# A change to a kernel

A Trainium2 kernel in Tile. Each change is traced through the code before it is run; then its result is given, and at the end why.

## The inputs

From the reference program:

~~~python
D_MODEL = 1024
BATCH = 1
SEQ = 512
DEPTH = 1
HEAD_DIM = 64
NA_HEADS = 8
NB_HEADS = 8
NB_KV_HEADS = 2
GRID_W = 64
NA_KH_MAX = 8
NA_KW = 16
WIN = 128
BLOCK = 128
ROPE_THETA = 10000.0
D_FF = 2816
EPS = 1e-6
WIDTH_A = NA_HEADS * HEAD_DIM
WIDTH_BQ = NB_HEADS * HEAD_DIM
WIDTH_BKV = NB_KV_HEADS * HEAD_DIM
D_IN = 3 * WIDTH_A + WIDTH_BQ + 2 * WIDTH_BKV + 2 * D_MODEL
SPLITS = (WIDTH_A, 2 * WIDTH_A, 3 * WIDTH_A,
          3 * WIDTH_A + WIDTH_BQ,
          3 * WIDTH_A + WIDTH_BQ + WIDTH_BKV,
          3 * WIDTH_A + WIDTH_BQ + 2 * WIDTH_BKV,
          3 * WIDTH_A + WIDTH_BQ + 2 * WIDTH_BKV + D_MODEL)
DEPTH_2 = 2
N_MIXERS = 2
CONV_K = 4
M_INNER = 2 * D_MODEL
M_HEADS = 4
M_DV = M_INNER // M_HEADS
M_DK = M_DV // 2
M_CHUNK = 64
R_WIDTH = 3 * D_MODEL // 2
R_BLOCKS = 8
R_BS = R_WIDTH // R_BLOCKS
LRU_C = 8.0
N_A = (DEPTH_2 + 1) // 2
N_B = DEPTH_2 // 2
_drawn_inputs = setup_inputs
def setup_inputs(seed=0):
    out = dict(first_inputs(seed))
    for name, value in second_inputs(seed + 1).items():
        if name != "x":
            out[name + "_2"] = value
    return out
def setup_inputs(seed=0):
    import zlib
    import numpy as np
    out = dict(_drawn_inputs(seed))
    spreads = {}
    factors = {'ffn1_norm': 3.975,
     'mix_norm': 8.0,
     'na_rpb': 5.038,
     'sink_logit': 8.0,
     'ffn2_norm': 4.755,
     'm_conv_b_2': 3.162,
     'm_b_i_2': 64.0,
     'm_skip_2': 3.59,
     'r_b_a_2': 55.734,
     'r_b_x_2': 29.102,
     'm_norm_w_2': 3.101}
    for name, (base, spread) in spreads.items():
        noise = np.random.default_rng([zlib.crc32(name.encode()), seed]).standard_normal(out[name].shape)
        drawn = base * np.exp(spread * noise) if base else spread * noise
        out[name] = __import__('jax').numpy.asarray(drawn.astype(out[name].dtype))
    for name, factor in factors.items():
        out[name] = (out[name] * factor).astype(out[name].dtype)
    return out
~~~

## The kernel

This version passes the check below. Parts that the changes do not touch are left out, as marked.

~~~python
from contextlib import ExitStack
import concourse.bass as bass
import concourse.tile as tile
from concourse import mybir
from concourse.masks import make_identity
from concourse._compat import with_exitstack
F32 = mybir.dt.float32
F32R = mybir.dt.float32r
AF = mybir.ActivationFunctionType
ALU = mybir.AluOpType
PSUM = bass.MemoryType.PSUM
P = 128
T = 512
D = 1024
KD = D // P
FF = 2816
KF = FF // P
EPS = 1e-6
NEG = -1e30
BIG = 3e38
WU = 1024
BOOST = 75
EVAC = 100
VEC = {}
_n = 0
for _name, _w in (
    ("g1", 8), ("gm", 8), ("g2", 8), ("gf", 8), ("l0", 8), ("l1", 8), ("fin", 8),
    ("mcw", 64), ("mcb", 16), ("mnw", 16), ("msk", 16),
    ("rcw", 48), ("rcb", 12), ("rba", 12), ("rbx", 12), ("lam", 12),
    ("sink", 8), ("bi", 1), ("bf", 1),
):
    VEC[_name] = (_n, _w)
    _n += _w
NVEC = _n
PAD = 478
@with_exitstack
def kernel_body(ctx: ExitStack, tc: tile.TileContext, a, out):
    nc = tc.nc
    V, S, G, PE = nc.vector, nc.scalar, nc.gpsimd, nc.tensor
    cp = ctx.enter_context(tc.tile_pool(name="cp", bufs=1))
    op = ctx.enter_context(tc.tile_pool(name="op", bufs=1))
    ap = ctx.enter_context(tc.tile_pool(name="ap", bufs=40))
    wp = ctx.enter_context(tc.tile_pool(name="wp", bufs=5))
    sp = ctx.enter_context(tc.tile_pool(name="sp", bufs=32))
    hp = ctx.enter_context(tc.tile_pool(name="hp", bufs=KD))
    rp = ctx.enter_context(tc.tile_pool(name="rp", bufs=2))
    xp = ctx.enter_context(tc.tile_pool(name="xp", bufs=18))
    vp = ctx.enter_context(tc.tile_pool(name="vp", bufs=5))
    pp = ctx.enter_context(tc.tile_pool(name="pp", bufs=4, space=PSUM))
    qp = ctx.enter_context(tc.tile_pool(name="qp", bufs=4, space=PSUM))
    def act_tile(dt=F32):
        return ap.tile([P, T], dt, tag="act", name="act")
    def bank():
        return pp.tile([P, T], F32, tag="bank", name="bank")
    def ctile(dt=F32):
        return xp.tile([P, T], dt, tag="chain", name="chain")
    def cbank():
        return qp.tile([P, T], F32, tag="cbank", name="cbank")
    def small(n):
        return sp.tile([P, 16], F32, tag="small", name="small")[:, :n]
    def f(t):
        return t.bitcast(F32)
    vec = cp.tile([P, NVEC + PAD], F32, tag="vec", name="vec")
    S.dma_start(vec[:, :NVEC], a["vec"])
    def vc(name, i=0, n=None):
        o, w = VEC[name]
        return vec[:, o + i : o + i + (1 if n is None else n)]
    ident = cp.tile([P, P], F32, tag="ident", name="ident")
    make_identity(nc, ident)
    ones = op.tile([P, T], F32, tag="ones", name="ones")
    V.memset(ones, 1.0)
    warm = cp.tile([P, 1], F32, tag="warm", name="warm")
    S.activation(warm, ones[:, :1], AF.Tanh)
    mhalf = cp.tile([P, 16], F32, tag="mhalf", name="mhalf")
    G.memset(mhalf, -0.5)
    def wload(src, cols=WU):
        with tc.high_priority(offset=BOOST):
            raw = wp.tile([P, WU], F32, tag="raw", name="raw", bufs=3)
            nc.sync.dma_start(raw[:, :cols], src)
            hi = wp.tile([P, WU], F32R, tag="hi", name="hi")
            S.copy(hi[:, :cols], raw[:, :cols])
            lo = wp.tile([P, WU], F32R, tag="lo", name="lo")
            V.tensor_tensor(lo[:, :cols], raw[:, :cols], f(hi[:, :cols]), op=ALU.subtract)
        return hi, lo
    with tc.high_priority(offset=1000):
        first = [wload(a["gu1"][0])]
    h = []
    for k in range(KD):
        t = hp.tile([P, T], F32, tag="h", name="h")
        with tc.high_priority(offset=1000):
            nc.sync.dma_start(t, a["xT"][k * P : (k + 1) * P, :])
        h.append(t)
    def mm3(ps, st, mv, start, stop):
        PE.matmul(ps, st[0], mv[0], start=start, stop=False)
        PE.matmul(ps, st[0], mv[1], start=False, stop=False)
        PE.matmul(ps, st[1], mv[0], start=False, stop=stop)
    def cut(pair, sl):
        return pair[0][:, sl], pair[1][:, sl]
    def split(x, mk=act_tile):
        hi = mk(F32R)
        S.copy(hi, x)
        lo = mk(F32R)
        V.tensor_tensor(lo, x, f(hi), op=ALU.subtract)
        return hi, lo
    def rowcol(t):
        return t.rearrange("p (r c) -> p r c", c=64)
    def colrow(t):
        return t.rearrange("p (c r) -> p r c", r=8)
    def operand(x, gain, perm=False):
        xs = []
        for k in range(KD):
            hi, lo = act_tile(F32R), act_tile(F32R)
            xi, hv, lv = (rowcol(x[k]), colrow(hi), colrow(lo)) if perm else (x[k], hi, lo)
            with tc.high_priority(offset=200):
                S.activation(hv, xi, AF.Copy, scale=gain[:, k : k + 1])
                V.scalar_tensor_tensor(lv, xi, gain[:, k : k + 1], f(hv), op0=ALU.mult, op1=ALU.subtract)
            xs.append((hi, lo))
        return xs
    def group(w, xs, ps=None, start=True, stop=True, base=0):
        if ps is None:
            ps = bank()
        n = len(xs)
        for k in range(n):
            c = (base + k) * P
            mm3(ps, cut(w, slice(c, c + P)), xs[k], start and k == 0, stop and k == n - 1)
        return ps
    def sumsq(x, perm=False, gain=None, fuse=False):
        acc = None
        for k in range(KD):
            sq = ctile()
            S.activation(sq, x[k], AF.Square, scale=1.0 if gain is None else gain[:, k : k + 1])
            if k == KD - 1:
                if fuse:
                    break
                t = ctile() if perm else sq
                v = (colrow(t), rowcol(sq), rowcol(acc)) if perm else (t, sq, acc)
                V.tensor_tensor(*v, op=ALU.add)
                sq = t
            elif k:
                V.tensor_tensor(sq, sq, acc, op=ALU.add)
            acc = sq
        ps = cbank()
        for b in range(4):
            c = slice(b * P, (b + 1) * P)
            PE.matmul(ps[:, b : b + 1], acc[:, c], ones[:, :1], start=True, stop=not fuse)
            if fuse:
                PE.matmul(ps[:, b : b + 1], sq[:, c], ones[:, :1], start=False, stop=True)
        return ps[:, :4]
    def rstd(ms):
        rs = small(4)
        V.tensor_scalar(rs, ms, 1.0 / D, EPS, op0=ALU.mult, op1=ALU.add)
        G.tensor_tensor(rs, rs, mhalf[:, :4], op=ALU.pow)
        return rs
    def rows(rs):
        ps = cbank()
        for b in range(4):
            PE.transpose(ps[:, b * P : (b + 1) * P], rs[:, b : b + 1].to_broadcast([P, P]), ident)
        rb = rp.tile([P, T], F32, tag="rb", name="rb")
        V.tensor_copy(rb, ps)
        return rb
    def stats(x, perm=False):
        rs = rstd(sumsq(x, perm))
        return rs, rows(rs)
    def silu2(ps, rb):
        g = act_tile()
        with tc.high_priority(offset=EVAC):
            V.tensor_tensor(g, ps, rb, op=ALU.mult)
        th = act_tile()
        S.activation(th, g, AF.Tanh, scale=0.5)
        s = act_tile()
        V.scalar_tensor_tensor(s, th, 1.0, g, op0=ALU.add, op1=ALU.mult)
        return s
    def ffn(x, gain, gu, dn, pre=None):
        xs = operand(x, gain)
        pre = pre or [wload(gu[0])]
        pre = [group(pre[n] if n < len(pre) else wload(gu[n]), xs, (bank if n < 2 else cbank)()) for n in range(4)]
        _, rb = stats(x)
        for k0 in range(0, KF, 8):
            k1 = min(KF, k0 + 8)
            pr = []
            for j in range(k0, k1):
                pg, pu = pre[2 * j : 2 * j + 2] if j < 2 else [group(wload(gu[2 * j + i]), xs) for i in range(2)]
                s = silu2(pg, rb)
                u = act_tile()
                with tc.high_priority(offset=EVAC):
                    V.tensor_tensor(u, pu, rb, op=ALU.mult)
                V.tensor_tensor(u, u, s, op=ALU.mult)
                pr.append(split(u))
            for o in range(KD):
                w = wload(dn[o][:, k0 * P : k1 * P], (k1 - k0) * P)
                ps = group(w, pr)
                with tc.high_priority(offset=EVAC):
                    V.scalar_tensor_tensor(x[o], ps, 0.25, x[o], op0=ALU.mult, op1=ALU.add)
    ffn(h, vc("g1", 0, 8), a["gu1"], a["dn1"], first)
    def mixer(x):
        xs = operand(x, vc("gm", 0, 8), perm=True)
        win = a["win"]
        pre = [group(wload(win[4 * (n % 2) + n // 2]), xs, (bank if n < 2 else cbank)()) for n in range(4)]
        rs, rb = stats(x, perm=True)
        def q_group(i):
            ps = pre[2 * i] if i < 2 else group(wload(win[i]), xs)
            t = act_tile()
            with tc.high_priority(offset=EVAC):
                V.scalar_tensor_tensor(t, ps, 0.125, rb, op0=ALU.mult, op1=ALU.mult)
            return t
        def k_group(i):
            ps = pre[2 * i + 1] if i < 2 else group(wload(win[4 + i]), xs)
            t = act_tile()
            with tc.high_priority(offset=EVAC):
                V.tensor_tensor(t, ps, rb, op=ALU.mult)
            return t
        def v_groups():
            vps = [bank() for _ in range(4)]
            for kk in range(4):
                w = wload(win[8 + kk])
                for b in range(4):
                    for j in range(2):
                        k = 2 * kk + j
                        mm3(vps[b], cut(xs[k], slice(b * P, b * P + P)), cut(w, slice(j * T, (j + 1) * T)),
                            k == 0, k == KD - 1)
            for b in range(4):
                t = vp.tile([P, T + 32], F32, tag="v", name="v")
                with tc.high_priority(offset=EVAC):
                    S.activation(t[:, :T], vps[b], AF.Copy, scale=rs[:, b : b + 1])
                va.append(t)
        rope_t = {}
        def rope_tables():
            for i in range(2):
                t = act_tile()
                S.dma_start(t, a["rope"][i])
                rope_t[i] = t
        def rope(ps, scale):
            t = act_tile()
            with tc.high_priority(offset=EVAC):
                V.scalar_tensor_tensor(rowcol(t), colrow(ps), scale, colrow(rb), op0=ALU.mult, op1=ALU.mult)
            r = act_tile()
            for q in range(4):
                s = q ^ 1
                nc.sync.dma_start(r[32 * q : 32 * q + 32, :], t[32 * s : 32 * s + 32, :])
            V.tensor_tensor(t, t, rope_t[0], op=ALU.mult)
            V.tensor_tensor(r, r, rope_t[1], op=ALU.mult)
            V.tensor_tensor(t, t, r, op=ALU.add)
            return t
        def kb_group():
            rope_tables()
            bk.append(rope(group(wload(win[16]), xs), 1.0))
        def qb_group(i):
            bq.append(rope(group(wload(win[12 + i]), xs), 0.125))
        def vb_group():
            ps = group(wload(win[17]), xs)
            t = act_tile()
            with tc.high_priority(offset=EVAC):
                V.tensor_tensor(rowcol(t), colrow(ps), colrow(rb), op=ALU.mult)
            pv = bank()
            for b in range(4):
                PE.transpose(pv[:, b * P : (b + 1) * P], t[:, b * P : (b + 1) * P], ident)
            vb = act_tile()
            S.copy(vb, pv)
            bv.append(vb)
        def gate(i):
            ps = group(wload(win[i]), xs)
            g = act_tile()
            with tc.high_priority(offset=EVAC):
                V.tensor_tensor(g, ps, rb, op=ALU.mult)
            S.activation(g, g, AF.Tanh, scale=0.5)
            return g
        def branch(br, o2, gts, y):
            w = wload(br[o2])
            for j in range(2):
                ps = group(w, y, base=4 * j)
                g = gts[2 * o2 + j]
                with tc.high_priority(offset=EVAC):
                    V.scalar_tensor_tensor(g, g, 1.0, ps, op0=ALU.add, op1=ALU.mult)
        def softmax(ps, n, e, bt, nm, sm, i, init):
            sx = ctile()
            V.tensor_tensor_reduce(sx[:, :n], ps, bt, scale=-1.0, scalar=init, op0=ALU.add, op1=ALU.min,
                                   accum_out=nm[:, i : i + 1])
            S.activation(e, sx[:, :n], AF.Exp, bias=nm[:, i : i + 1], scale=-1.0, accum_out=sm[:, i : i + 1])
        qc, kc, va, bk, bq, bv, ga, gb, ya, yb = ([] for _ in range(10))
        bias = {}
        def bias_tile(i):
            if i not in bias:
                bias[i] = ctile()
                S.dma_start(bias[i], a["bias"][i])
        def na_scores(i, hf):
            bias_tile(i)
            if hf:
                bias_tile(4 + i // 2)
            wid = (256, 256) if hf == 0 else (256, 128)
            pss = [cbank() for _ in range(2)]
            ros = [slice(64 * e, 64 * e + 64) for e in range(2)]
            for j in range(2):
                b = 2 * hf + j
                for e, ro in enumerate(ros):
                    pj = pss[e][:, 256 * j : 256 * j + wid[j]]
                    if b < 3:
                        PE.matmul(pj, qc[i][ro, 64 + 128 * b : 192 + 128 * b], kc[i][ro, 128 * b : 128 * b + 256],
                                  start=True, stop=True)
                    else:
                        PE.matmul(pj[0:64], qc[i][ro, 0:64], kc[i][ro, 0:128], start=True, stop=True)
                        PE.matmul(pj[64:128], qc[i][ro, 448:512], kc[i][ro, 384:512], start=True, stop=True)
            pms = []
            for e, ps in enumerate(pss):
                nm, sm, rc = small(2), small(2), small(2)
                pm = ctile()
                for j in range(2):
                    if 2 * hf + j < 3:
                        bt = bias[i][:, e * 256 : e * 256 + 256]
                    else:
                        bt = bias[4 + i // 2][:, (2 * (i % 2) + e) * 128 : (2 * (i % 2) + e) * 128 + 128]
                    c = slice(256 * j, 256 * j + wid[j])
                    softmax(ps[:, c], wid[j], pm[:, c], bt, nm, sm, j, BIG)
                V.reciprocal(rc, sm)
                for j in range(2):
                    c = slice(256 * j, 256 * j + wid[j])
                    V.tensor_scalar(pm[:, c], pm[:, c], rc[:, j : j + 1], None, op0=ALU.mult)
                pms.append(pm)
            return pms, sum(wid)
        def na_values(i, hf, po, pms, tot):
            ptcs = []
            for e, pm in enumerate(pms):
                pt = (cbank, bank)[e]()
                for c in range(0, tot, P):
                    PE.transpose(pt[:, c : c + P], pm[:, c : c + P], ident)
                ptc = ctile()
                S.copy(ptc[:, :tot], pt[:, :tot])
                ptcs.append(ptc)
            for j in range(2):
                b = 2 * hf + j
                for kb in range(2):
                    for e, ptc in enumerate(ptcs):
                        ro = slice(64 * e, 64 * e + 64)
                        hd = slice((2 * i + e) * 64, (2 * i + e) * 64 + 64)
                        if b < 3:
                            c = 256 * j + kb * P
                            PE.matmul(po[ro, 64 + 128 * b : 192 + 128 * b], va[b + kb][:, hd], ptc[:, c : c + P],
                                      start=kb == 0, stop=kb == 1)
                        elif kb == 0:
                            PE.matmul(po[ro, 0:64], va[0][:, hd], ptc[:, 256:320], start=True, stop=True)
                        else:
                            PE.matmul(po[ro, 448:512], va[3][:, hd], ptc[:, 320:384], start=True, stop=True)
        mask, nsink = [], []
        def gqa_consts():
            m = ctile()
            G.memset(m[:, :384], 0.0)
            G.affine_select(m[:, 0:128], m[:, 0:128], pattern=[[1, 128]], compare_op=ALU.is_ge, fill=NEG,
                            base=0, channel_multiplier=-1)
            G.affine_select(m[:, 256:384], m[:, 256:384], pattern=[[-1, 128]], compare_op=ALU.is_ge, fill=NEG,
                            base=0, channel_multiplier=1)
            mask.append(m)
            t = cp.tile([P, 8], F32, tag="nsink", name="nsink")
            V.tensor_scalar(t, vc("sink", 0, 8), -1.0, None, op0=ALU.mult)
            nsink.append(t)
        def gqa_scores(nb, fills):
            b0, b1 = max(0, nb - 1), min(4, nb + 2)
            n = (b1 - b0) * P
            mo = (b0 - nb + 1) * P
            ros = [slice(64 * g, 64 * g + 64) for g in range(2)]
            nms, sms = ([small(4) for _ in range(2)] for _ in range(2))
            es = ([], [])
            for i in range(4):
                pss = [cbank() for _ in range(2)]
                for ps, ro in zip(pss, ros):
                    PE.matmul(ps[:, :n], bq[i][ro, nb * P : nb * P + P], bk[0][ro, b0 * P : b1 * P],
                              start=True, stop=True)
                for g, ps in enumerate(pss):
                    e = ctile()
                    softmax(ps[:, :n], n, e[:, :n], mask[0][:, mo : mo + n], nms[g], sms[g], i,
                            nsink[0][:, 4 * g + i : 4 * g + i + 1])
# ... lines 370 to 381 left out
        def gqa_values(nb, po, es):
            b0, b1 = max(0, nb - 1), min(4, nb + 2)
            for kb in range(b0, b1):
                ptcs = []
# ... lines 386 to 396 left out
        def gqa_out(nb, po):
            if not yb:
                yb.extend((act_tile(F32R), act_tile(F32R)) for _ in range(4))
            for i in range(4):
                hv, lv = (colrow(z)[:, 2 * nb : 2 * nb + 2, :] for z in yb[i])
                pi = rowcol(po)[:, 2 * i : 2 * i + 2, :]
                S.copy(hv, pi)
                V.tensor_tensor(lv, pi, f(hv), op=ALU.subtract)
        def add_gate(lst, i):
            lst.append(gate(i))
# ... lines 407 to 418 left out
        def fills(n=1):
            for _ in range(n):
                if fill:
                    fill.pop()()
        its = [(i, hf) for i in range(4) for hf in range(2)]
# ... lines 424 to 449 left out
        mg = []
        for o in range(KD):
            V.tensor_tensor(ga[o], ga[o], gb[o], op=ALU.add)
            mg.append(split(ga[o]))
        for o in range(KD):
            ps = group(wload(a["wout"][o]), mg)
            with tc.high_priority(offset=EVAC):
                V.scalar_tensor_tensor(rowcol(x[o]), colrow(ps), 0.5, rowcol(x[o]), op0=ALU.mult, op1=ALU.add)
    mixer(h)
    ffn(h, vc("g2", 0, 8), a["gu2"], a["dn2"])
    def mlstm(x):
        g0 = small(8)
        V.tensor_tensor(g0, vc("gf", 0, 8), vc("l0", 0, 8), op=ALU.mult)
        xs = operand(x, g0)
        psf = group(wload(a["mif"]), xs, cbank())
        pre = [group(wload(a["mh"][0][j]), xs) for j in range(2)]
        s1 = sumsq(x)
        s2 = sumsq(x, gain=vc("gf", 0, 8))
        rs1 = rstd(s1)
        ms = small(4)
        V.tensor_tensor(ms, rs1, rs1, op=ALU.mult)
        V.tensor_tensor(ms, ms, s2, op=ALU.mult)
        rs = rstd(ms)
        V.tensor_tensor(rs, rs, rs1, op=ALU.mult)
        rsh = small(4)
        V.tensor_scalar(rsh, rs, 0.5, None, op0=ALU.mult)
        rb = rows(rs)
        nwh = cp.tile([P, 16], F32, tag="nwh", name="nwh")
        V.tensor_scalar(nwh, vc("mnw", 0, 16), 0.5, None, op0=ALU.mult)
        skq = cp.tile([P, 16], F32, tag="skq", name="skq")
        V.tensor_scalar(skq, vc("msk", 0, 16), 0.25, None, op0=ALU.mult)
        R = slice(0, 4)
        gT, em, cT = (cp.tile([P, 16], F32, tag=n, name=n) for n in ("gT", "em", "cT"))
        def row():
            return ctile()[R, :]
        def gate_rows():
            it, ft = row(), row()
            V.tensor_tensor(it, psf[0:4, :], rb[0:4, :], op=ALU.mult)
            V.tensor_scalar(it, it, vc("bi")[R], None, op0=ALU.add)
            V.tensor_tensor(ft, psf[32:36, :], rb[32:36, :], op=ALU.mult)
            V.tensor_scalar(ft, ft, vc("bf")[R], None, op0=ALU.add)
            ps = cbank()
            for b in range(4):
                PE.transpose(ps[:, 4 * b : 4 * b + 4], ft[:, b * P : (b + 1) * P], ident[R, R])
            fT, t = small(16), small(16)
            V.tensor_copy(fT, ps[:, :16])
            V.scalar_tensor_tensor(t, fT, -1.0, fT, op0=ALU.mult, op1=ALU.max)
            S.activation(t, t, AF.Exp, scale=-1.0)
            l = log1p(t, lambda: small(16))
            V.scalar_tensor_tensor(fT, fT, 0.0, l, op0=ALU.min, op1=ALU.subtract)
            ps = cbank()
            for b in range(4):
                PE.transpose(ps[R, b * P : (b + 1) * P], fT[:, 4 * b : 4 * b + 4], ident)
            ct, gt, cm = row(), row(), row()
            V.tensor_tensor_scan(ct, ones[R, :], ps[R, :], 0.0, op0=ALU.mult, op1=ALU.add)
            V.tensor_tensor(gt, it, ct, op=ALU.subtract)
            V.tensor_tensor_scan(cm, ones[R, :], gt, 0.0, op0=ALU.mult, op1=ALU.max)
            V.tensor_tensor(ct, ct, cm, op=ALU.add)
            ps = cbank()
            for i, t in enumerate((gt, ct, cm)):
                for b in range(4):
                    c = 16 * i + 4 * b
                    PE.transpose(ps[:, c : c + 4], t[:, b * P : (b + 1) * P], ident[R, R])
            V.tensor_copy(gT, ps[:, 0:16])
            S.activation(em, ps[:, 16:32], AF.Exp, scale=-1.0)
            V.tensor_copy(cT, ps[:, 32:48])
        def residual():
            rb1 = rows(rs1)
            for k in range(KD):
                V.scalar_tensor_tensor(x[k], x[k], vc("gf", k), rb1, op0=ALU.mult, op1=ALU.mult)
        st = [dict() for _ in range(4)]
        def z_proj(hd):
            st[hd]["z2"] = [silu2(group(wload(a["mh"][hd][4 + j]), xs), rb) for j in range(4)]
        def x_proj(hd):
            xm, xr = [], []
            for j in range(4):
                ps = pre.pop(0) if pre else group(wload(a["mh"][hd][j]), xs)
                t = act_tile()
                with tc.high_priority(offset=EVAC):
                    V.tensor_tensor(t, ps, rb, op=ALU.mult)
                xm.append(split(t))
                xr.append(t)
            st[hd].update(xm=xm, xr=xr)
        def x_conv(hd):
            xc2, xcs = [], []
            for j, t in enumerate(st[hd].pop("xr")):
                c = conv(t, "mcw", 16, "mcb", 4 * hd + j)
                th = act_tile()
                S.activation(th, c, AF.Tanh, scale=0.5)
                V.scalar_tensor_tensor(c, th, 1.0, c, op0=ALU.add, op1=ALU.mult)
                xc2.append(c)
                xcs.append(split(c))
            st[hd].update(xc2=xc2, xcs=xcs)
        def v_proj(hd):
            xm = st[hd].pop("xm")
            vps = [bank() for _ in range(4)]
            for kk in range(2):
                w = wload(a["mh"][hd][14 + kk])
                for b in range(4):
                    for j in range(2):
                        k = 2 * kk + j
                        mm3(vps[b], cut(xm[k], slice(b * P, b * P + P)), cut(w, slice(j * T, (j + 1) * T)),
                            k == 0, k == 3)
            vt = []
            for b in range(4):
                hi = vp.tile([P, T + 32], F32R, tag="v", name="v")
                lo = act_tile(F32R)
                with tc.high_priority(offset=EVAC):
                    S.copy(hi[:, :T], vps[b])
                    V.tensor_tensor(lo, vps[b], f(hi[:, :T]), op=ALU.subtract)
                G.memset(hi[:, T : T + 2].bitcast(F32), 1.0)
                vt.append((hi, lo))
            st[hd]["v"] = vt
        def qk_proj(hd):
            xcs = st[hd].pop("xcs")
            qk = []
            for i in range(2):
                w = wload(a["mh"][hd][12 + i])
                w3 = tuple(z.rearrange("p (k m) -> p k m", k=4) for z in w)
                for m in range(2):
                    ps = bank()
                    for k in range(4):
                        mm3(ps, tuple(z[:, k, m * P : (m + 1) * P] for z in w3), xcs[k], k == 0, k == 3)
                    t = act_tile()
                    with tc.high_priority(offset=EVAC):
                        S.activation(t, ps, AF.Copy, scale=(1.0 / 32, 0.5)[i])
                    qk.append(t)
            st[hd]["qk"] = qk
        def o_proj(hd):
            ops = [bank() for _ in range(4)]
            for kk in range(4):
                w = wload(a["mh"][hd][8 + kk])
                for b in range(4):
                    for j in range(2):
                        k = 2 * kk + j
                        mm3(ops[b], cut(xs[k], slice(b * P, b * P + P)), cut(w, slice(j * T, (j + 1) * T)),
                            k == 0, k == KD - 1)
            ot = []
            for b in range(4):
                t = ctile()
                with tc.high_priority(offset=EVAC):
                    S.activation(t, ops[b], AF.Tanh, scale=rsh[:, b : b + 1])
                ot.append(t)
            st[hd]["o"] = ot
        def scores(hd):
            qk = st[hd].pop("qk")
            ps = cbank()
            for b in range(4):
                c = 4 * b + hd
                PE.transpose(ps[:, b * P : (b + 1) * P], cT[:, c : c + 1].to_broadcast([P, P]), ident)
            cb = ctile()
            V.tensor_copy(cb, ps)
            sm = []
            for s in range(4):
                n = T - s * P
                ps = cbank()
                for k in range(2):
                    PE.matmul(ps[:, :n], qk[2 + k][:, s * P : s * P + P], qk[k][:, s * P :], start=k == 0, stop=k == 1)
                e = ctile()
                V.tensor_scalar(e[:, :n], cb[:, s * P :], gT[:, 4 * s + hd : 4 * s + hd + 1], 0.0,
                                op0=ALU.subtract, op1=ALU.max)
                S.activation(e[:, :n], e[:, :n], AF.Exp, scale=-1.0)
                G.affine_select(e[:, :P], e[:, :P], pattern=[[1, P]], compare_op=ALU.is_ge, fill=0.0,
                                base=0, channel_multiplier=-1)
                V.tensor_tensor(e[:, :n], ps[:, :n], e[:, :n], op=ALU.mult)
                hi, lo = act_tile(F32R), act_tile(F32R)
                S.copy(hi[:, :n], e[:, :n])
                V.tensor_tensor(lo[:, :n], e[:, :n], f(hi[:, :n]), op=ALU.subtract)
                sm.append((hi, lo))
            st[hd]["sm"] = sm
        def numer(hd):
            sm, vt, qp = st[hd].pop("sm"), st[hd].pop("v"), st[hd]["o"]
            s1, s2, dn, ss = small(4), small(4), small(4), small(4)
            for b in range(4):
                pa, pb = cbank(), cbank()
                for s in range(b + 1):
                    wh, wl = cut(sm[s], slice((b - s) * P, (b - s) * P + P))
                    vh, vl = vt[s]
                    for ps, c0, c1, n in ((pa, 0, 256, 256), (pb, 256, 514, 258)):
                        PE.matmul(ps[:, :n], wh, vh[:, c0:c1], start=s == 0, stop=False)
                        PE.matmul(ps[:, :256], wh, vl[:, c0 : c0 + 256], start=False, stop=False)
                        PE.matmul(ps[:, :n], wl, vh[:, c0:c1], start=False, stop=s == b)
                V.tensor_copy(dn[:, b : b + 1], pb[:, 256:257])
                t = qp[b]
                V.scalar_tensor_tensor(t[:, :256], t[:, :256], 1.0, pa[:, :256], op0=ALU.add, op1=ALU.mult,
                                       accum_out=s1[:, b : b + 1])
                V.scalar_tensor_tensor(t[:, 256:], t[:, 256:], 1.0, pb[:, :256], op0=ALU.add, op1=ALU.mult,
                                       accum_out=s2[:, b : b + 1])
            V.tensor_tensor(s1, s1, s2, op=ALU.add)
            V.tensor_scalar(s1, s1, -1.0 / T, None, op0=ALU.mult)
            for b in range(4):
                t = ctile()
                S.activation(t, qp[b], AF.Square, bias=s1[:, b : b + 1], accum_out=ss[:, b : b + 1])
            w_ = small(4)
            V.scalar_tensor_tensor(dn, dn, -1.0, dn, op0=ALU.mult, op1=ALU.max)
            V.tensor_tensor(dn, dn, em.rearrange("p (b h) -> p h b", h=4)[:, hd, :], op=ALU.max)
            V.reciprocal(w_, dn)
            V.tensor_scalar(w_, w_, 0.5, None, op0=ALU.mult)
            V.tensor_tensor(ss, ss, w_, op=ALU.mult)
# ... lines 649 to 652 left out
            for b in range(4):
                V.tensor_scalar(qp[b], qp[b], s1[:, b : b + 1], w_[:, b : b + 1], op0=ALU.add, op1=ALU.mult)
        def y_out(hd):
            qp, xc2, z2 = st[hd].pop("o"), st[hd].pop("xc2"), st[hd].pop("z2")
            ys = []
            for j in range(4):
                ps = cbank()
                for b in range(4):
                    PE.transpose(ps[:, b * P : (b + 1) * P], qp[b][:, j * P : (j + 1) * P], ident)
                i = 4 * hd + j
                S.activation(xc2[j], xc2[j], AF.Copy, scale=skq[:, i : i + 1])
                V.scalar_tensor_tensor(xc2[j], ps, nwh[:, i : i + 1], xc2[j], op0=ALU.mult, op1=ALU.add)
                V.tensor_tensor(xc2[j], xc2[j], z2[j], op=ALU.mult)
                ys.append(split(xc2[j], ctile))
            st[hd]["y"] = ys
        def out_proj(hd, o0=0, o1=4):
            ys = st[hd]["y"]
            for o2 in range(o0, o1):
                w = wload(a["mo"][hd][o2])
                for j in range(2):
                    ps = group(w, ys, base=4 * j)
                    o = 2 * o2 + j
                    with tc.high_priority(offset=EVAC):
                        V.tensor_tensor(x[o], ps, x[o], op=ALU.add)
        x_proj(0)
# ... lines 678 to 683 left out
        for hd in range(3):
            scores(hd)
            (o_proj if hd else v_proj)(hd)
            numer(hd)
            z_proj(hd + 1)
# ... lines 689 to 706 left out
        V.tensor_scalar(z, y, 2.0, None, op0=ALU.add)
        V.reciprocal(z, z)
        V.tensor_tensor(z, z, y, op=ALU.mult)
        z2 = mk()
        V.tensor_tensor(z2, z, z, op=ALU.mult)
# ... lines 712 to 715 left out
        V.scalar_tensor_tensor(p, p, 1.0, z, op0=ALU.add, op1=ALU.mult)
        V.tensor_scalar(p, p, 2.0, None, op0=ALU.mult)
        return p
    def conv(t, w, nt, b, i):
        c = act_tile()
        V.tensor_scalar(c, t, vc(w, 3 * nt + i), vc(b, i), op0=ALU.mult, op1=ALU.add)
        for j in range(2, -1, -1):
            s = 3 - j
            V.scalar_tensor_tensor(c[:, s:], t[:, : T - s], vc(w, j * nt + i), c[:, s:], op0=ALU.mult, op1=ALU.add)
        return c
    mlstm(h)
    def rglru(x):
        xs = operand(x, vc("l1", 0, 8))
        pre = [group(wload(a["rxr"][j]), xs, (bank if j < 2 else cbank)()) for j in range(3)]
        _, rb = stats(x)
# ... lines 731 to 736 left out
        S.activation(t, t, AF.Exp, scale=-1.0)
# ... lines 738 to 740 left out
        V.tensor_tensor(spl, spl, l, op=ALU.add)
        sp4, sp2 = small(12), small(12)
        V.tensor_scalar(sp4, spl, -4.0, None, op0=ALU.mult)
        V.tensor_scalar(sp2, spl, 2.0, None, op0=ALU.mult)
        blocks = ((0, 0), (1, 0), (0, 1), (1, 1), (2, 1), (1, 2), (2, 2))
        st = [dict() for _ in range(4)]
        def x_proj(p):
            xc, xcs = [], []
            for j in range(3):
                i = 3 * p + j
                ps = pre.pop(0) if pre else group(wload(a["rxr"][i]), xs)
                t = act_tile()
                with tc.high_priority(offset=EVAC):
                    V.tensor_tensor(t, ps, rb, op=ALU.mult)
                c = conv(t, "rcw", 12, "rcb", i)
                xc.append(c)
                xcs.append(split(c))
            st[p].update(xc=xc, xcs=xcs)
        def g_proj(p):
            st[p]["z2"] = [silu2(group(wload(a["rg"][3 * p + j]), xs), rb) for j in range(3)]
# ... lines 761 to 777 left out
        def recur(p):
# ... lines 779 to 797 left out
            return ys
        def out_proj(hf, ys, o0=0, o1=KD):
            for o in range(o0, o1):
                ps = group(wload(a["ro"][hf][o], 6 * P), ys)
                with tc.high_priority(offset=EVAC):
                    V.scalar_tensor_tensor(x[o], ps, 0.25, x[o], op0=ALU.mult, op1=ALU.add)
# ... lines 804 to 845 left out
def layouts(inputs):
    import numpy as np
    i = {k: np.asarray(v) for k, v in inputs.items()}
    def kt(w):
        k, m = w.shape
        return np.ascontiguousarray(w.reshape(k // P, P, m).transpose(1, 0, 2)).reshape(P, -1)
    def cols(w):
        return [kt(w[:, c : c + P]) for c in range(0, w.shape[1], P)]
    def kpairs(w):
        return [kt(w[k : k + 2 * P]) for k in range(0, w.shape[0], 2 * P)]
# ... lines 856 to 862 left out
    a["win"] = np.stack(
        cols(w[:, 0:512]) + cols(w[:, 512:1024]) + kpairs(w[:, 1024:1536])
        + cols(w[:, 1536:2048][:, perm]) + cols(w[:, 2048:2304]) + cols(w[:, 2304:]))
    def two(w):
        c = cols(w)
        return np.stack([np.concatenate(c[j : j + 2], axis=1) for j in range(0, 8, 2)])
# ... lines 869 to 879 left out
    b1 = b.reshape(4, 2, P, 256).transpose(0, 2, 1, 3).reshape(4, P, 512)
# ... lines 881 to 883 left out
    b2 = e.reshape(2, 4, P, P).transpose(0, 2, 1, 3).reshape(2, P, 512)
# ... lines 885 to 917 left out
    def pv(v):
        return v.reshape(-1, P).T
    def head4(v):
        o = np.zeros((P, 1), np.float32)
        o[:4, 0] = v
        return o
    parts = {
# ... lines 925 to 930 left out
        "lam": pv(i["r_lam_2"][0]), "sink": np.tile(i["sink_logit"][0][None, :], (P, 1)),
# ... lines 932 to 935 left out
def kernel(**inputs):
# ... lines 937 to 942 left out
    args = {
        k: nc.dram_tensor(f"in_{k}_dram", v.shape, mybir.dt.from_np(v.dtype), kind="ExternalInput").ap()
        for k, v in lay.items()
    }
    out = nc.dram_tensor("out_0_dram", (T, D), F32, kind="ExternalOutput").ap()
# ... lines 948 to 950 left out
    got = r.results[0]["out_0_dram"]
    return got[None]
~~~

## The check

Each version is built for the chip and then run in the instruction-level simulator with its race detector on. The run must end, and the outputs must be finite and agree with the reference within bounds. A version can fail by a data race, a semaphore race, a deadlock, NaN or inf, wrong values, a read of memory that it has not written, or a refusal by the build. The simulator fills memory that was never written with NaN and refuses most reads of bytes that still belong to an earlier tile. Tile gives a tile its slot at its first write; tiles of one tag take their slots in the order in which the code first writes them, while other ready work may be reordered; a deadlock over slots is found when the kernel is built.

## Change 1, to the kernel above

~~~diff
--- before.py
+++ after.py
@@ -39,9 +39,10 @@
     V, S, G, PE = nc.vector, nc.scalar, nc.gpsimd, nc.tensor
     cp = ctx.enter_context(tc.tile_pool(name="cp", bufs=1))
     op = ctx.enter_context(tc.tile_pool(name="op", bufs=1))
-    ap = ctx.enter_context(tc.tile_pool(name="ap", bufs=40))
+    ap = ctx.enter_context(tc.tile_pool(name="ap", bufs=34))
     wp = ctx.enter_context(tc.tile_pool(name="wp", bufs=5))
     sp = ctx.enter_context(tc.tile_pool(name="sp", bufs=32))
+    gp = ctx.enter_context(tc.tile_pool(name="gp", bufs=2))
     hp = ctx.enter_context(tc.tile_pool(name="hp", bufs=KD))
     rp = ctx.enter_context(tc.tile_pool(name="rp", bufs=2))
     xp = ctx.enter_context(tc.tile_pool(name="xp", bufs=18))
@@ -75,7 +76,7 @@
     G.memset(mhalf, -0.5)
     def wload(src, cols=WU):
         with tc.high_priority(offset=BOOST):
-            raw = wp.tile([P, WU], F32, tag="raw", name="raw", bufs=3)
+            raw = wp.tile([P, WU], F32, tag="raw", name="raw", bufs=4)
             nc.sync.dma_start(raw[:, :cols], src)
             hi = wp.tile([P, WU], F32R, tag="hi", name="hi")
             S.copy(hi[:, :cols], raw[:, :cols])
@@ -170,27 +171,181 @@
         s = act_tile()
         V.scalar_tensor_tensor(s, th, 1.0, g, op0=ALU.add, op1=ALU.mult)
         return s
+    def raw_load(parts, adds):
+        raw = wp.tile([P, WU], F32, tag="raw", name="raw", bufs=4)
+        c = 0
+        for src in parts:
+            n = src.shape[-1]
+            nc.sync.dma_start(raw[:, c : c + n], src)
+            c += n
+        if adds is not None:
+            G.dma_start(raw.rearrange("p (r c) -> p r c", r=2), adds.unsqueeze(1).to_broadcast([P, 2, T]),
+                        accum_op=ALU.add)
+        return raw
+    def wsplit(raw):
+        hi = wp.tile([P, WU], F32R, tag="hi", name="hi")
+        S.copy(hi, raw)
+        lo = wp.tile([P, WU], F32R, tag="lo", name="lo")
+        V.tensor_tensor(lo, raw, f(hi), op=ALU.subtract)
+        return hi, lo
+    class Pair:
+        def __init__(self, top, low):
+            self.top, self.low, self.w = top, low, {}
+        def load(self):
+            top, low = self.top, self.low
+            with tc.high_priority(offset=BOOST):
+                self.r2 = raw_load([low[:, T:], top[:, :T]], low[:, :T])
+                self.r1 = raw_load([top], None)
+        def halves(self, raw, one, two):
+            hl = wsplit(raw)
+            self.w[one], self.w[two] = cut(hl, slice(0, T)), cut(hl, slice(T, WU))
+        def first(self):
+            with tc.high_priority(offset=BOOST):
+                self.halves(self.r1, "a11", "a12")
+                self.halves(self.r2, "s1", "s3")
+        def sums(self):
+            r1, r2 = self.r1, self.r2
+            with tc.high_priority(offset=BOOST):
+                V.tensor_tensor(r2[:, :T], r2[:, :T], r1[:, :T], op=ALU.add)
+                V.tensor_tensor(r2[:, T:], r2[:, :T], r1[:, T:], op=ALU.add)
+                self.halves(r2, "s2", "s4")
+        def last(self):
+            with tc.high_priority(offset=BOOST):
+                t = vp.tile([P, T + 32], F32, tag="v", name="v")
+                nc.sync.dma_start(t[:, :T], self.low[:, T:])
+                hi = vp.tile([P, T + 32], F32R, tag="v", name="v")
+                S.copy(hi[:, :T], t[:, :T])
+                lo = vp.tile([P, T + 32], F32R, tag="v", name="v")
+                V.tensor_tensor(lo[:, :T], t[:, :T], f(hi[:, :T]), op=ALU.subtract)
+            self.w["a22"] = cut((hi, lo), slice(0, T))
+    HT = T // 2
+    L, R = slice(0, HT), slice(HT, T)
+    def xhalves(x, gain, rb):
+        b = {n: [] for n in ("b11", "b21", "b22", "t1", "t2", "t3", "t4")}
+        def step(k):
+            xn = []
+            for i in (k, k + 4):
+                t = act_tile()
+                V.scalar_tensor_tensor(t, x[i], gain[:, i : i + 1], rb, op0=ALU.mult, op1=ALU.mult)
+                xn.append(t)
+            one, two = xn
+            b1 = act_tile(F32R)
+            S.copy(b1[:, L], one[:, L])
+            V.tensor_tensor(b1[:, R], one[:, L], f(b1[:, L]), op=ALU.subtract)
+            b["b11"].append((b1[:, L], b1[:, R]))
+            b2 = split(two)
+            b["b21"].append(cut(b2, L))
+            b["b22"].append(cut(b2, R))
+            t12, t34 = ctile(), ctile()
+            V.tensor_tensor(t12[:, L], one[:, L], one[:, R], op=ALU.subtract)
+            V.scalar_tensor_tensor(t12[:, R], t12[:, L], -1.0, two[:, R], op0=ALU.mult, op1=ALU.subtract)
+            V.tensor_tensor(t34[:, L], two[:, R], one[:, R], op=ALU.subtract)
+            V.scalar_tensor_tensor(t34[:, R], t12[:, R], -1.0, two[:, L], op0=ALU.mult, op1=ALU.subtract)
+            for t, n in ((t12, ("t1", "t2")), (t34, ("t3", "t4"))):
+                pr = split(t, ctile)
+                b[n[0]].append(cut(pr, L))
+                b[n[1]].append(cut(pr, R))
+        return b, step
+    def product(ps, w, xk):
+        for k in range(4):
+            mm3(ps, cut(w, slice(k * P, k * P + P)), xk[k], k == 0, k == 3)
+    def quarters(t):
+        return t.rearrange("p (r c) -> p r c", c=HT)
+    def twice(t):
+        return t.unsqueeze(1).to_broadcast([P, 2, HT])
+    def pair_products(pair, b, nxt, between):
+        w = pair.w
+        if nxt:
+            nxt.load()
+        m = bank()
+        product(m[:, L], w["a11"], b["b11"])
+        p1 = ctile()
+        with tc.high_priority(offset=EVAC):
+            S.copy(p1[:, L], m[:, L])
+        c1, c2 = cbank(), cbank()
+        product(c1[:, L], w["a12"], b["b21"])
+        if nxt:
+            nxt.first()
+        between(0)
+        product(c2[:, L], w["s1"], b["t1"])
+        product(c2[:, R], w["s3"], b["t3"])
+        product(c1[:, R], w["s2"], b["t2"])
+        t = gp.tile([P, 2 * T], F32, tag="four", name="four")
+        v = act_tile()
+        with tc.high_priority(offset=EVAC):
+            V.tensor_tensor(quarters(t)[:, 0:4:3], quarters(c1), twice(p1[:, L]), op=ALU.add)
+            V.tensor_tensor(quarters(v), quarters(c2), twice(t[:, 3 * HT :]), op=ALU.add)
+            V.scalar_tensor_tensor(t[:, 3 * HT :], c2[:, R], 1.0, v[:, L], op0=ALU.mult, op1=ALU.add)
+        between(1)
+        c3 = bank()
+        product(c3[:, L], w["s4"], b["b22"])
+        if nxt:
+            nxt.sums()
+        product(c3[:, R], w["a22"], b["t4"])
+        if nxt:
+            nxt.last()
+        with tc.high_priority(offset=EVAC):
+            V.tensor_tensor(t[:, HT : 3 * HT], c3, v, op=ALU.add)
+        g, u = t[:, :T], t[:, T:]
+        th = act_tile()
+        S.activation(th, g, AF.Tanh, scale=0.5)
+        V.scalar_tensor_tensor(g, th, 1.0, g, op0=ALU.add, op1=ALU.mult)
+        V.scalar_tensor_tensor(u, u, -1.0, g, op0=ALU.mult, op1=ALU.mult)
+        return split(u)
     def ffn(x, gain, gu, dn, pre=None):
         xs = operand(x, gain)
         pre = pre or [wload(gu[0])]
         pre = [group(pre[n] if n < len(pre) else wload(gu[n]), xs, (bank if n < 2 else cbank)()) for n in range(4)]
         _, rb = stats(x)
-        for k0 in range(0, KF, 8):
-            k1 = min(KF, k0 + 8)
-            pr = []
-            for j in range(k0, k1):
-                pg, pu = pre[2 * j : 2 * j + 2] if j < 2 else [group(wload(gu[2 * j + i]), xs) for i in range(2)]
-                s = silu2(pg, rb)
-                u = act_tile()
-                with tc.high_priority(offset=EVAC):
-                    V.tensor_tensor(u, pu, rb, op=ALU.mult)
-                V.tensor_tensor(u, u, s, op=ALU.mult)
-                pr.append(split(u))
-            for o in range(KD):
-                w = wload(dn[o][:, k0 * P : k1 * P], (k1 - k0) * P)
-                ps = group(w, pr)
-                with tc.high_priority(offset=EVAC):
-                    V.scalar_tensor_tensor(x[o], ps, 0.25, x[o], op0=ALU.mult, op1=ALU.add)
+        def plain(j):
+            pg, pu = pre[2 * j : 2 * j + 2] if j < 2 else [group(wload(gu[2 * j + i]), xs) for i in range(2)]
+            s = silu2(pg, rb)
+            u = act_tile()
+            with tc.high_priority(offset=EVAC):
+                V.tensor_tensor(u, pu, rb, op=ALU.mult)
+            V.tensor_tensor(u, u, s, op=ALU.mult)
+            return split(u)
+        def down(o, w, base, us):
+            ps = group(w, us, base=base)
+            with tc.high_priority(offset=EVAC):
+                V.scalar_tensor_tensor(x[o], ps, 0.25, x[o], op0=ALU.mult, op1=ALU.add)
+        def down_two(o, k0):
+            c = slice(k0 * P, k0 * P + T)
+            with tc.high_priority(offset=BOOST):
+                raw = raw_load([dn[o][:, c], dn[o + 1][:, c]], None)
+                return wsplit(raw)
+        b, step = xhalves(x, gain, rb)
+        pr = [plain(0), plain(1)]
+        for k in range(4):
+            step(k)
+        pr += [plain(2), plain(3)]
+        def down_job(j):
+            if j >= 20:
+                return lambda i: None
+            o, got, us = 2 * (j % 4), [], old
+            def step(i):
+                if i < 0:
+                    got.append(down_two(o, 4 * (j // 4 - 1)))
+                else:
+                    down(o + i, got[0], 4 * i, us)
+            return step
+        cur = Pair(gu[8], gu[9])
+        cur.load()
+        cur.first()
+        cur.sums()
+        cur.last()
+        old, new = pr, []
+        for j in range(4, KF):
+            nxt = Pair(gu[2 * j + 2], gu[2 * j + 3]) if j + 1 < KF else None
+            job = down_job(j)
+            job(-1)
+            new.append(pair_products(cur, b, nxt, job))
+            cur = nxt
+            if j % 4 == 3 and j < 19:
+                old, new = new, []
+        for o in range(KD):
+            dw = wload(dn[o][:, 16 * P :], 6 * P)
+            down(o, dw, 0, new)
     ffn(h, vc("g1", 0, 8), a["gu1"], a["dn1"], first)
     def mixer(x):
         xs = operand(x, vc("gm", 0, 8), perm=True)
@@ -225,8 +380,9 @@
                 va.append(t)
         rope_t = {}
         def rope_tables():
+            both = gp.tile([P, 2 * T], F32, tag="four", name="four")
             for i in range(2):
-                t = act_tile()
+                t = both[:, i * T : (i + 1) * T]
                 S.dma_start(t, a["rope"][i])
                 rope_t[i] = t
         def rope(ps, scale):
@@ -257,9 +413,15 @@
             vb = act_tile()
             S.copy(vb, pv)
             bv.append(vb)
+        room = []
         def gate(i):
             ps = group(wload(win[i]), xs)
-            g = act_tile()
+            if i < 20:
+                if not room:
+                    room.append(gp.tile([P, 2 * T], F32, tag="four", name="four"))
+                g = room[0][:, (i - 18) * T : (i - 17) * T]
+            else:
+                g = act_tile()
             with tc.high_priority(offset=EVAC):
                 V.tensor_tensor(g, ps, rb, op=ALU.mult)
             S.activation(g, g, AF.Tanh, scale=0.5)
@@ -566,11 +728,12 @@
             for i in range(2):
                 w = wload(a["mh"][hd][12 + i])
                 w3 = tuple(z.rearrange("p (k m) -> p k m", k=4) for z in w)
+                both = gp.tile([P, 2 * T], F32, tag="four", name="four")
                 for m in range(2):
                     ps = bank()
                     for k in range(4):
                         mm3(ps, tuple(z[:, k, m * P : (m + 1) * P] for z in w3), xcs[k], k == 0, k == 3)
-                    t = act_tile()
+                    t = both[:, m * T : (m + 1) * T]
                     with tc.high_priority(offset=EVAC):
                         S.activation(t, ps, AF.Copy, scale=(1.0 / 32, 0.5)[i])
                     qk.append(t)
~~~

### Trace

1. The hunks, in order.
 - Pools: `ap` goes from 40 to 34 slots of 2 KiB; new pool `gp` has 2 slots of tag "four", 4 KiB each.
 - `wload`: tag "raw" goes from 3 to 4 slots of 4 KiB.
 - Helpers: `raw_load` (with an accumulating DMA from `G`), `wsplit`, `Pair`, `xhalves`, `product`, `pair_products`. They touch raw, hi, lo, v, act, chain, four, bank and cbank.
 - `ffn`: blocks 0 to 3 stay plain, blocks 4 to 21 use seven half-size products, and down projections are interleaved.
 - `rope_tables`, `gate` (i of 18 and 19) and `qk_proj` take halves of "four" tiles.

2. Space per partition: −6·2048 + 2·4096 + 4096 = 0 bytes. The total is unchanged.

3. Algebra. Let A21 and A22 be the negated halves of `low`. `raw_load([low[:, T:], top[:, :T]], low[:, :T])` gives r2 = [−S1 | S3], where S1 = A21+A22 and S3 = A11−A21. `sums` makes r2[:T] = −S1+A11 = −S2, then r2[T:] = −S2+A12 = S4. On the other side `t12[:, L]` = B11−B12 = −T1, `t12[:, R]` = T1−B22 = −T2, `t34[:, L]` = T3 and `t34[:, R]` = T2−B21 = T4. The products are therefore P5 = s1·t1, P6 = s2·t2, P7 = s3·t3, P3 = s4·B22 and −P4 = a22·t4. The signs agree with Winograd's form.

4. Recombination. c1 = [P2|P6], c2 = [P5|P7], c3 = [P3|−P4]. `quarters(t)[:, 0:4:3]` receives P1+P2 = C11 and U2 = P1+P6. v = [U2+P5 | U2+P7]. Quarter 3 becomes P7+U2+P5 = C22. Quarters 1 and 2 become C12 and C21. All four quarters of t are written before `g` and `u` are read. u is the negated up value, and `scalar_tensor_tensor(u, u, -1.0, g, ...)` restores it. `xhalves` already applies gain and rb, so no later rb is missing.

5. Does a second `start` in one bank spoil the first half? In the Trainium skill's PSUM rules, `first_mm` clears written-bits across the bank and leaves the data. Each L product ends before the R product of that bank in the code, and matmuls to one bank keep their queue order. c3's a22 could be ready before s4, yet the same order covers it. P1 has bank m to itself, and only `p1[:, L]` is written and read.

6. Operands. Each vector op has at most one PSUM input (c1, c2 or c3), and everything starts at partition 0. The accumulating DMA comes from `G`, where the skill's DMA rules place accumulate; its destination names each element once and only the source repeats. It overlaps the two sync DMAs on the same raw tile, so Tile orders it after them by semaphore.

7. Weight slots. Program order of hi/lo per trip: d_j, A', S13', S24'. With five slots, S13' reuses A_j, last read by `product(c1[:, L], w["a12"], ...)`, which precedes `nxt.first()`. S24' reuses S13_j, read by c2 before `sums`. Before the next d, S24_j has been read by c3 L. raw holds at most r1, r2 and one d, within four. Tag v needs cur's hi and lo plus three, which is five. No cycle here.

8. Indices. j=4: `down_two(0, 0)` uses pr. j=7 swaps, so j=8 uses k0=4; j=16 to 19 use k0=12 with blocks 12 to 15. j=19 does not swap, so `new` ends with blocks 16 to 21, six entries against `16 * P` and six blocks. `us` is bound at `down_job(j)`, before the swap. The last pair reads gu[42] and gu[43] of 44.

9. Chain slots in `xhalves`: 12 kept before step 3, plus t12, t34 and four split tiles = 18, exactly the pool. Later there are 16 plus p1.

10. Act slots in `ffn`. After plain(0) and plain(1): 16 xs + 4. Step 3 peaks at 20+9+2+1+2 = 34, which fits. plain(2) then stands at 32 and needs g, th and s, 35 in program order. Is that a deadlock? The groups of plain(2) and plain(3) need only four banks and weight slots, no act tile. They can run ahead and release xs. The stall clears. The pair loop stays below 30.

11. Act slots in `mlstm`. At scores(1): xs 16, z2 4, xc2 4, v lo 4, sm 8 = 36 against 34. Earlier there were four qk tiles too, making 40. xs cannot go, because z_proj(2) and z_proj(3) evacuate into act tiles behind sm. However 28 + 6 = 34 admits sm[0..2]. `numer` trips b=0, 1 and 2 need only those, and evacuate into chain and small tiles. In b=3 the s=0 matmuls of pa and pb precede s=3, so sm[0] is released, and then sm[3] gets its slots. The score of s=3 leaves PSUM through a chain tile, so it blocks no cbank. This closes.

12. x_conv(0): xs 16 + xm 8; at j=2 the count is 34, and c for j=3 needs one more. The four `qk_proj` groups can issue their k=0 matmuls into four banks, which releases xcs[0]. At scores(0), xm can be released by the v_proj matmuls, which need banks only. Both stalls clear by reordering.

13. "four" tiles. rope's `both` and `room[0]` fill the two mixer slots. qk takes two per head, popped by `scores(hd)` before the next head. i=18 writes 0:T and i=19 writes T:2T. Each half is written before it is read.

14. `mixer` moves four tiles out of act but loses six slots; its order is partly left out, as is rglru's, so neither total can be formed.

15. Accuracy: all seven products keep the three-term hi/lo form, and the sums are fp32. The extra cancellation is small.

16. Weighing: no certain fault is found. The riskiest access is the sm tile allocation at 34 act slots, closed by `for s in range(b + 1)` letting sm[0] finish before sm[3]. The slot count admits sm[0..2] exactly. The forecast is a pass, with a slot deadlock in mixer or rglru as the main residual risk.

Verdict before the run: it passes the check (chance of passing: 70 in 100).

### Result

The version passed the check. It also gave the right result on a Trainium2 chip.

## Why change 1 passed

A near version deadlocked:

~~~text
DeadlockException: Deadlock detected!
Tile act_10816 (needed by I-10817, InstActivation from kernel.py::737) is waiting for a slot of tag 'act' (without tag= or offset=, a tile's tag is its name) of pool 'ap' (bufs=34); all of that tag's slots are held by act_10062, act_10063, act_10066, act_10067, act_10070, act_10071, act_10074, act_10075, act_10078, act_10079, act_10082, act_10083, act_10086, act_10087, act_10090, act_10091, act_10271, act_10273, act_10277, act_10279, act_10314, act_10316, act_10351, act_10353, act_10390, act_10427, act_10464, act_10501, act_10566, act_10578, act_10590, act_10602, act_10780, act_10795.
[cut]
~~~

From that version to this one:

~~~diff
--- before.py
+++ after.py
@@ -729,9 +729,10 @@
                 w = wload(a["mh"][hd][12 + i])
                 w3 = tuple(z.rearrange("p (k m) -> p k m", k=4) for z in w)
+                both = gp.tile([P, 2 * T], F32, tag="four", name="four")
                 for m in range(2):
                     ps = bank()
                     for k in range(4):
                         mm3(ps, tuple(z[:, k, m * P : (m + 1) * P] for z in w3), xcs[k], k == 0, k == 3)
-                    t = act_tile()
+                    t = both[:, m * T : (m + 1) * T]
                     with tc.high_priority(offset=EVAC):
                         S.activation(t, ps, AF.Copy, scale=(1.0 / 32, 0.5)[i])
~~~

The near version stopped in `qk_proj(0)`. The near version evacuated into `t = act_tile()`. Its message lists 34 holders; by id order and spacing they are likely 16 `xs`, 8 `xm`, 4 `z2`, 4 `xc2` and 2 `qk` tiles. By the line numbers of the diff's hunk, line 737 is the `S.activation(t, ps, AF.Copy, ...)` of `qk_proj`, so `act_10816` is a `qk` tile, and by its id the third.

The `xm` slots return only when `v_proj(0)` has read them. That needs four tiles of tag "bank", and `pp` has four. The third and fourth `qk` results still occupy two, waiting for act slots. Since every `xm` tile is read for all four `vps`, none is released: a cycle.

The passing version writes `t = both[:, m * T : (m + 1) * T]`. One "four" tile per `i` makes two, exactly the slots of `gp`, whose earlier users are finished by then. All four banks empty without an act slot, `v_proj` runs and `xm` returns. That slots are handed out in first-write order is in the check's text; that a slot is held until its tile's last reader is how Tile releases tiles.

The trace in hindsight. Step 13 touched the deciding move of `qk` to "four", but checked only its slots. Step 12 came nearest: "xm can be released by the v_proj matmuls, which need banks only" never asked who holds those banks; the near version failed there.

False: step 12, "xs 16 + xm 8; at j=2 the count is 34". The message's ids put four tiles, likely `z2`, before the convolution tiles. So 16 + 8 + 4 + 4 `xr` = 32 before `x_conv`, and 34 already after j=0. The release of `xcs[0]`, repeated for `xcs[1]` and `xcs[2]` by the k=1 and k=2 matmuls, still clears it. That order lies in left-out lines.

Steps 11 and 14 rested partly on left-out lines; the pass settles step 16's residual doubt about mixer and rglru.

To carry over: when a change shrinks an SBUF tag, check each PSUM evacuation into that tag: if the slot it waits for is freed only by matmuls that need more tiles of the same PSUM tag than the waiting results leave, giving the evacuation a different pool can break the cycle, as here.
